# A change to a kernel

A Trainium2 kernel in raw Bass. Each change is traced through the code before it is run; then its result is given, and at the end why.

## The inputs

From the reference program:

~~~python
D_MODEL = 1024
BATCH = 1
SEQ = 1024
DEPTH = 2
DEC_BATCH = 8
DEC_SEQ = 4
PAST_LEN = 2048
PAGE_SIZE = 128
N_A_LAYERS = DEPTH // 2
N_B_LAYERS = DEPTH - N_A_LAYERS
SSM_GROUP = 16
SSM_GROUPS = D_MODEL // SSM_GROUP
SSM_STATE = 64
DT_MIN = 1e-3
DT_MAX = 1e-1
HEAD_DIM = 64
HEADS_PER_BRANCH = D_MODEL // HEAD_DIM
KV_HEADS_PER_BRANCH = 4
Q_PER_KV = HEADS_PER_BRANCH // KV_HEADS_PER_BRANCH
BRANCHES = ((128, 1), (512, 4), (2048, 16))
N_BRANCH = len(BRANCHES)
Q_WIDTH = N_BRANCH * HEADS_PER_BRANCH * HEAD_DIM
KV_WIDTH = N_BRANCH * 2 * KV_HEADS_PER_BRANCH * HEAD_DIM
ATTN_OUT = HEADS_PER_BRANCH * HEAD_DIM
D_FF = 4 * D_MODEL
ROPE_THETA = 10000.0
NORM_EPS = 1e-6
MAX_Q_BLOCK = 128
kernel_name = "yoco_s5_dilated_swa_decode_step"
~~~

The reference program's inputs, by name, type and shape:

~~~text
x_prompt: float32 [1, 1024, 1024]
x_sample: float32 [8, 4, 1024]
cache_kv_w128: float32 [8, 128, 2, 4, 64]
cache_kv_w512: float32 [8, 512, 2, 4, 64]
cache_kv_w2048: float32 [8, 2048, 2, 4, 64]
state_ssm_re: float32 [1, 8, 64, 64]
state_ssm_im: float32 [1, 8, 64, 64]
norm_mix: float32 [2, 1024]
norm_ffn: float32 [2, 1024]
ssm_a_re: float32 [1, 64, 64]
ssm_a_im: float32 [1, 64, 64]
ssm_log_dt: float32 [1, 64]
ssm_b_re: float32 [1, 64, 64, 16]
ssm_b_im: float32 [1, 64, 64, 16]
ssm_c_re: float32 [1, 64, 16, 64]
ssm_c_im: float32 [1, 64, 16, 64]
ssm_d: float32 [1, 1024]
w_glu: float32 [1, 1024, 2048]
kv_norm: float32 [1024]
w_kv: float32 [1024, 1536]
w_q: float32 [1, 1024, 3072]
w_o: float32 [1, 1024, 1024]
w_up: float32 [2, 1024, 4096]
w_down: float32 [2, 4096, 1024]
final_norm: float32 [1024]
~~~

## The kernel

This version passes the check below. Parts that the changes do not touch are left out, as marked.

~~~python
import concourse.bass as bass
from concourse import mybir
from contextlib import ExitStack
F32 = mybir.dt.float32
F32R = mybir.dt.float32r
ACT = mybir.ActivationFunctionType
ALU = mybir.AluOpType
AX = mybir.AxisListType
D = 1024
SEQ = 1024
NS, TS = 8, 4
NSMP = NS * TS
NT = SEQ + NSMP
KT = D // 128
TG, TW = 3, NT // 3
G, PST, GC = 64, 64, 16
NQ = G // 2
L = 8
NCH = SEQ // L
FF = 4 * D
HD = 64
NKV = 4
EPS = 1e-6
BR = ((128, 1), (512, 4), (2048, 16))
NTT = SEQ // 128
NEG = -1.0e30
H_AT = 0
RS_AT = H_AT + KT * NT * 4
TMP_AT = RS_AT + NT * 4
SMALL_AT = TMP_AT + 2 * NT * 4
# ... lines 31 to 33 left out
HIDL_AT = HIDH_AT + 4 * NT * 4
RAW_AT = HIDL_AT + 4 * NT * 4
# ... lines 36 to 38 left out
class Signals:
    def __init__(self, m, phase):
        self.m, self.phase = m, phase
    def __call__(self, name):
        sem = self.m.nc.alloc_semaphore(name=f"{self.phase}_{name}")
        self.m.used.append(sem)
        return sem
# ... lines 46 to 61 left out
        self.ps = ctx.enter_context(nc.psum_tensor("PS", [128, 8, 512], F32))
        self.h = self.at("H", [128, KT, NT], F32, H_AT)
        self.rs = self.at("RS", [128, NT], F32, RS_AT)
        self.tmp = self.at("TMP", [128, 2, NT], F32, TMP_AT)
        self.ident = self.at("IDENT", [128, 128], F32, SMALL_AT)
        self.ones = self.at("ONES", [128, 128], F32R, SMALL_AT + 512)
        self.gain = self.at("GAIN", [128, 7, KT], F32, SMALL_AT + 1024)
# ... lines 69 to 71 left out
        self.hidh = self.at("HIDH", [128, 4, NT], F32R, HIDH_AT)
        self.hidl = self.at("HIDL", [128, 4, NT], F32R, HIDL_AT)
        self.raw = self.at("RAW", [128, 2, 2048], F32, RAW_AT)
        self.wh = self.at("WH", [128, 2, 2048], F32R, WH_AT)
        self.wl = self.at("WL", [128, 2, 2048], F32R, WL_AT)
# ... lines 77 to 80 left out
    def at(self, name, shape, dt, offset):
        return self.nc.alloc_sbuf_tensor_at(name, shape, dt, offset=self.base + offset)
    def dram(self, name, shape):
        return self.nc.dram_tensor(name, shape, F32).ap()
class Ahead:
    def __init__(self, nc, m, sig, loads):
        self.nc, self.m, self.loads = nc, m, loads
        self.w_in, self.w_hi, self.w_lo = [sig("w_in0"), sig("w_in1")], sig("w_hi"), sig("w_lo")
        self.per_slot = 16 * len([s for s, _, _ in loads if s == 0])
    def load(self, sp, slot=None):
        for at, dst, src in self.loads:
            if slot is None or at == slot:
                sp.dma_start(dst, src).then_inc(self.w_in[at], 16)
    def hi(self, act, slot=None):
        for s in range(2) if slot is None else (slot,):
            act.wait_ge(self.w_in[s], self.per_slot)
            self.nc.scalar.activation(self.m.wh[:, s, :], self.m.raw[:, s, :], ACT.Copy).then_inc(self.w_hi, 1)
    def lo(self, dve, slot=None):
        for s in range(2) if slot is None else (slot,):
            dve.wait_ge(self.w_hi, s + 1)
            self.nc.vector.tensor_tensor(self.m.wl[:, s, :], self.m.raw[:, s, :], f32(self.m.wh[:, s, :]),
                                         ALU.subtract).then_inc(self.w_lo, 1)
G_MIX0, G_MIX1, G_FFN0, G_FFN1, G_KV, G_FIN, G_SKIP = range(7)
def f32(ap):
    return ap.bitcast(F32)
class Norm:
    def __init__(self, nc, m, gain, at, frees=0, sums=0):
# ... lines 108 to 110 left out
        self.x_free, self.x_hi, self.x_lo, self.squared, self.gathered, self.parts, self.summed, self.mean, self.final = m.norm_signals
        self.nc, self.m, self.gain, self.n = nc, m, gain, m.norms
        m.norms += 1
        self.at8, self.at7, self.at2, self.frees, self.sums = KT * self.n, (KT - 1) * self.n, 2 * self.n, frees, sums
        self.sq = m.at(f"SQ{self.n}", [128, 2, NT], F32, at)
        self.sqr = m.at(f"SQR{self.n}", [128, 2, NT], F32R, at)
    def hi(self, act, k):
        scale = 1.0 if self.gain is None else self.m.gain[:, self.gain, k:k + 1]
        self.nc.scalar.activation(self.m.xh[:, k, :], self.m.h[:, k, :], ACT.Copy, scale=scale).then_inc(self.x_hi, 1)
# ... lines 120 to 130 left out
    def square(self, act, k):
        if k >= 2:
            act.wait_ge(self.gathered, self.at7 + k - 1)
        self.nc.scalar.activation(self.sq[:, 0 if k else 1, :], self.m.h[:, k, :], ACT.Square).then_inc(self.squared, 1)
    def gather(self, dve, k):
        if k == 0:
            return
        dve.wait_ge(self.squared, self.at8 + k + 1)
        if k >= 2:
            dve.wait_ge(self.gathered, self.at7 + k - 1)
        self.nc.vector.tensor_tensor(self.sq[:, 1, :], self.sq[:, 1, :], self.sq[:, 0, :], ALU.add).then_inc(self.gathered, 1)
    def split_sum(self, dve):
        dve.wait_ge(self.gathered, self.at7 + KT - 1)
        self.nc.vector.tensor_copy(self.sqr[:, 0, :], self.sq[:, 1, :]).then_inc(self.parts, 1)
        dve.wait_ge(self.parts, self.at2 + 1)
        self.nc.vector.tensor_tensor(self.sqr[:, 1, :], self.sq[:, 1, :], f32(self.sqr[:, 0, :]), ALU.subtract).then_inc(self.parts, 1)
# ... lines 147 to 153 left out
def product(nc, m, bank, wh, wl, xh, xl, kn, sem, ready=None, freed=None, ts=range(TG)):
    for k in range(kn):
        if ready:
            ready(k)
        for t in ts:
            c = slice(t * TW, (t + 1) * TW)
            out = m.ps[:, bank + t, 0:TW]
            nc.tensor.matmul(out, wh(k), xh[:, k, c], start=(k == 0), stop=False)
            nc.tensor.matmul(out, wh(k), xl[:, k, c], start=False, stop=False)
        for t in ts:
            c = slice(t * TW, (t + 1) * TW)
            mm = nc.tensor.matmul(m.ps[:, bank + t, 0:TW], wl(k), xh[:, k, c], start=False, stop=(k == kn - 1))
# ... lines 166 to 169 left out
def banks(m, s):
    return m.ps[:, 3 * s:3 * s + 3, 0:TW]
def cols3(ap):
    return ap.rearrange("p (t c) -> p t c", t=TG)
def mlp_ahead(nc, m, phase, w_up):
    up_v = w_up.rearrange("(k p) n -> p k n", p=128)
    return Ahead(nc, m, Signals(m, phase), [(j, m.raw[:, j, :].rearrange("p (k n) -> p k n", k=KT),
                                             up_v[:, :, 256 * j:256 * j + 256]) for j in range(2)])
def mlp_phase(nc, m, block, phase, ahead, norm, free, w_up, w_down, tail):
    NC_ = FF // 512
    up_v = w_up.rearrange("(k p) n -> p k n", p=128)
    down_v = w_down.rearrange("(k p) n -> p k n", p=128)
    sig = Signals(m, phase)
    w_in, w_hi, w_lo, done = ahead.w_in, ahead.w_hi, ahead.w_lo, sig("done")
# ... lines 184 to 190 stand in the diff
            src = up_v[:, :, bass.ds(c * 512 + 256 * j, 256)]
            dst = raw.rearrange("p (k n) -> p k n", k=KT)
        else:
            src = down_v[:, bass.ds(c * 4, 4), 512 * (j - 2):512 * (j - 1)]
            dst = raw.rearrange("p (k n) -> p k n", k=4)
        sp.dma_start(dst, src).then_inc(w_in[j % 2], 16)
    def is_last(c):
        return isinstance(c, int) and c == NC_ - 1
    @block.sync
    def _(sp):
        def body(c):
            for j in range(4):
                if is_last(c) and j >= 2:
                    continue
                sp.wait_ge(w_lo, 4 * c + j + 1)
                load(sp, c + (j + 2) // 4, (j + 2) % 4)
        peeled(sp, NC_, body)
        tail.load(sp)
    @block.scalar
    def _(act):
        def split_hi(c, j):
            act.wait_ge(w_in[j % 2], 16 * (2 * c + j // 2) + 16)
            nc.scalar.activation(m.wh[:, j % 2, :], m.raw[:, j % 2, :], ACT.Copy).then_inc(w_hi, 1)
        def body(c):
            for j in range(4):
                if j < 2:
                    for i in (2 * j, 2 * j + 1):
                        act.wait_ge(done, 12 * c + i + 1)
                        if i or not isinstance(c, int) or c:
                            act.wait_ge(sq, 4 * c + i)
# ... lines 221 to 223 left out
                        nc.scalar.activation(m.hidh[:, i, :], m.tmp[:, 0, :], ACT.Square).then_inc(hid_hi, 1)
# ... lines 225 to 228 left out
                act.wait_ge(done, 12 * c + USED[j])
# ... lines 230 to 232 left out
    def _(dve):
        def split_lo(c, j):
            dve.wait_ge(w_hi, 4 * c + j + 1)
            nc.vector.tensor_tensor(m.wl[:, j % 2, :], m.raw[:, j % 2, :], f32(m.wh[:, j % 2, :]),
                                    ALU.subtract).then_inc(w_lo, 1)
        def mean(part):
            dve.wait_ge(norm.summed, norm.sums + part + 1)
            if part == 0:
                ins = nc.vector.tensor_scalar(m.rs[:, 0:SEQ].rearrange("p (b n) -> p b n", b=2), m.ps[:, 6:8, :], 1.0 / D, EPS,
                                              ALU.mult, ALU.add)
            else:
                ins = nc.vector.tensor_scalar(m.rs[:, SEQ:NT], m.ps[:, 6, 0:NSMP], 1.0 / D, EPS, ALU.mult, ALU.add)
            ins.then_inc(norm.mean, 1)
        norm.split_sum(dve)
        def body(c):
            first = isinstance(c, int) and c == 0
            for j in range(4):
                if j < 2:
                    for i in (2 * j, 2 * j + 1):
                        dve.wait_ge(relu, 4 * c + i + 1)
                        if i or not first:
                            dve.wait_ge(hid_lo, 4 * c + i)
                        nc.vector.tensor_tensor(m.tmp[:, 1, :], m.tmp[:, 0, :], m.tmp[:, 0, :],
                                                ALU.mult).then_inc(sq, 1)
                        dve.wait_ge(sq, 4 * c + i + 1)
                        dve.wait_ge(hid_hi, 4 * c + i + 1)
                        nc.vector.tensor_tensor(m.hidl[:, i, :], m.tmp[:, 1, :], f32(m.hidh[:, i, :]),
                                                ALU.subtract).then_inc(hid_lo, 1)
                        if first and i in (1, 2):
                            mean(i - 1)
                else:
                    for i in range(4):
                        f = 4 * (j - 2) + i
# ... lines 266 to 271 stand in the diff
                        else:
                            dve.wait_ge(added, 8 * c - 7 + f)
                        hv = cols3(m.h[:, f, :])
                        nc.vector.tensor_tensor(hv, banks(m, f % 2), hv, ALU.add).then_inc(added, 1)
                        if is_last(c):
                            tail.dve(dve, f)
                if is_last(c) and j >= 2:
                    continue
                split_lo(c + (j + 2) // 4, (j + 2) % 4)
            if first:
                nc.vector.reciprocal(m.rs[:], m.rs[:]).then_inc(inverse, 1)
        peeled(dve, NC_, body)
    @block.tensor
    def _(pe):
        def body(c):
            first = isinstance(c, int) and c == 0
            for j in range(4):
                pe.wait_ge(w_lo, 4 * c + j + 1)
                wh, wl = m.wh[:, j % 2, :], m.wl[:, j % 2, :]
                if j < 2:
                    for i in (2 * j, 2 * j + 1):
# ... lines 293 to 296 left out
                        else:
                            pe.wait_ge(added, 8 * c - 1 + i)
                        o = 128 * (i % 2)
                        product(nc, m, 3 * (i % 2), lambda k: wh[:, 256 * k + o:256 * k + o + 128],
                                lambda k: wl[:, 256 * k + o:256 * k + o + 128], m.xh, m.xl, KT, done,
                                (lambda k: norm.ready(pe, k)) if first and i == 0 else None)
                        if first and i == 1:
                            norm.sum_up(pe, [(m.ps[:, 6, :], 0), (m.ps[:, 7, :], 512)])
                        if first and i == 2:
                            pe.wait_ge(norm.mean, norm.sums + 1)
                            norm.sum_up(pe, [(m.ps[:, 6, 0:NSMP], SEQ)])
                else:
                    for i in range(4):
                        f = 4 * (j - 2) + i
                        if f < 2:
                            pe.wait_ge(relu, 4 * c + 3 + f)
# ... lines 313 to 318 stand in the diff
                            for t in range(TG):
                                q = slice(t * TW, (t + 1) * TW)
                                w = wh[:, 512 * k + o:512 * k + o + 128]
                                out = m.ps[:, 3 * (f % 2) + t, 0:TW]
                                nc.tensor.matmul(out, w, m.hidh[:, k, q], start=(k == 0), stop=False)
                                nc.tensor.matmul(out, w, m.hidl[:, k, q], start=False, stop=False)
                            for t in range(TG):
                                q = slice(t * TW, (t + 1) * TW)
                                mm = nc.tensor.matmul(m.ps[:, 3 * (f % 2) + t, 0:TW],
                                                      wl[:, 512 * k + o:512 * k + o + 128],
                                                      m.hidh[:, k, q], start=False, stop=(k == 3))
                        mm.then_inc(done, 1)
        peeled(pe, NC_, body)
def mix_blocks(w, b, gated):
    wv = w.rearrange("(k p) n -> p k n", p=128)
    if gated:
        return [(0, wv[:, :, bass.ds(b * 128 + D, 128)]), (128, wv[:, :, bass.ds(b * 128, 128)])]
    return [(0, wv[:, :, bass.ds(b * 256, 256)])]
def mix_ahead(nc, m, phase, w, gated):
    sig = Signals(m, phase)
# ... lines 339 to 341 left out
def mix_product_phase(nc, m, block, phase, w, gated, ahead, norm, w_next, before=None, ready=None):
    NB = KT if gated else KT // 2
    sig = Signals(m, phase)
    w_in, w_hi, w_lo = ahead.w_in, ahead.w_hi, ahead.w_lo
    done, added = sig("done"), sig("added")
# ... lines 347 to 363 left out
    def _(sp):
        def body(c):
            for s in range(2):
                sp.wait_ge(w_lo, 2 * c + s + 1)
# ... lines 368 to 373 left out
    def _(act):
        def split_hi(b2, s):
            act.wait_ge(w_in[s], per_load * b2 + per_load)
            nc.scalar.activation(m.wh[:, s, :], m.raw[:, s, :], ACT.Copy).then_inc(w_hi, 1)
        def body(c):
            for s in range(2):
                if gated:
                    act.wait_ge(done, 4 * c + 2 * s + 1)
# ... lines 382 to 384 left out
                if last(c) and s:
                    for k in range(KT):
                        if k < KT - 1:
                            act.wait_ge(norm.x_free, norm.frees + k + 1)
                        else:
                            act.wait_ge(done, 2 * NB)
                        act.wait_ge(added, k + 1)
# ... lines 392 to 395 left out
                else:
                    act.wait_ge(done, 4 * c + 2 * s + 2)
# ... lines 398 to 403 left out
    def _(dve):
        def split_lo(n, s):
            dve.wait_ge(w_hi, n + 1)
            nc.vector.tensor_tensor(m.wl[:, s, :], m.raw[:, s, :], f32(m.wh[:, s, :]),
                                    ALU.subtract).then_inc(w_lo, 1)
        def add_gated(c, s):
            dve.wait_ge(gate, 2 * c + s + 1)
            dve.wait_ge(done, 4 * c + 2 * s + 2)
            if s or not isinstance(c, int) or c:
                dve.wait_ge(added, 2 * c + s)
# ... lines 414 to 417 left out
            nc.vector.tensor_tensor(hv, hv, m.tmp[:, 1, :], ALU.add).then_inc(added, 1)
        def add(c, s, i):
            dve.wait_ge(done, 4 * c + 2 * s + i + 1)
            hv = m.h[:, bass.ds(4 * c + 2 * s + i, 1), :].rearrange("p a (t n) -> p (a t) n", t=TG)
            nc.vector.tensor_tensor(hv, banks(m, i), hv, ALU.add).then_inc(added, 1)
# ... lines 423 to 447 left out
    def _(pe):
        def body(c):
            first = isinstance(c, int) and c == 0
            for s in range(2):
                pe.wait_ge(w_lo, 2 * c + s + 1)
                wh, wl = m.wh[:, s, :], m.wl[:, s, :]
                for i in range(2):
                    if s or not first:
                        if not gated:
                            pe.wait_ge(added, 4 * c + 2 * s + i - 1)
# ... lines 458 to 504 left out
        at = m.at
# ... lines 506 to 565 left out
        sig = Signals(m, "s5")
# ... lines 567 to 573 left out
        self.squared, self.rs_step, self.root, self.u_rows, self.u_smp, self.u_zero, self.b_zero = (
            sig(n) for n in ("squared", "rs_step", "root", "u_rows", "u_smp", "u_zero", "b_zero"))
# ... lines 576 to 594 left out
def s5_phase(nc, m, block, s, f, a, outs, ahead):
    ps = m.ps
    S = lambda i: s.scr[:, i, :]
# ... lines 598 to 612 left out
    def _(sp):
        sp.dma_start(m.ident[:], a["c_ident"]).then_inc(f.ident_in, 16)
# ... lines 615 to 640 left out
    def _(pool):
# ... lines 642 to 653 left out
        step = Chain(pool, f.rs_step)
        for x in range(2):
            rs = s.rsq[:, :, set_of(x)]
# ... lines 657 to 661 left out
            pool.wait_ge(f.root, 2 * x + 2)
# ... lines 663 to 673 left out
        def load_x(u):
            t, half = unit(u)
            src = xp[:, t, :] if t < L else xs_rows
            pool.dma_start(s.xr_of(u)[0:h_rows(u), :], src[:, 512 * half:512 * half + 512]).then_inc(f.xr_in[u % 4], 16)
# ... lines 678 to 697 left out
    def _(act):
        def square(t):
# ... lines 700 to 704 left out
            nc.scalar.activation(s.junk[:, t % 2], s.xt[:, t, :], ACT.Square, accum_out=s.rsq[:, 0, TS + t:TS + t + 1]).then_inc(f.squared, 1)
        def root(x):
            act.wait_ge(f.rs_step, 5 * x + 1)
            rs = s.rsq[:, :, set_of(x)]
            nc.scalar.activation(rs[:, 1], rs[:, 0], ACT.Ln).then_inc(f.root, 1)
            act.wait_ge(f.root, 2 * x + 1)
            nc.scalar.activation(rs[:, 3], rs[:, 1], ACT.Exp, scale=-0.5).then_inc(f.root, 1)
        def scale_samples():
            act.wait_ge(f.rs_step, 5)
            us = s.urs[:, TS * GC:TS * GC + G * TS * GC].rearrange("n (g t c) -> n g t c", t=TS, c=GC)
            for t in range(TS):
                nc.scalar.activation(us[:, :, t, :], s.sxt[:, t, :].rearrange("p (g c) -> p g c", c=GC), ACT.Copy,
                                     scale=s.rsq[0:NS, 1, t:t + 1]).then_inc(f.u_smp, 1)
        def scale_rows(lo, n):
            for t in range(lo, lo + n):
                nc.scalar.activation(s.ur[:, :, t, :], s.xt[:, t, :].rearrange("p (g c) -> p g c", c=GC), ACT.Copy,
                                     scale=s.rsq[:, 1, TS + t:TS + t + 1]).then_inc(f.u_rows, 1)
# ... lines 722 to 743 left out
        nc.scalar.activation(S(3), S(2), ACT.Exp).then_inc(f.act_v, 1)
        act.wait_ge(f.step_v, 2)
        nc.scalar.activation(S(5), S(4), ACT.Exp).then_inc(f.act_v, 1)
        act.wait_ge(f.step_v, 9)
        nc.scalar.activation(S(8), S(7), ACT.Sin).then_inc(f.act_v, 1)
        nc.scalar.activation(S(9), S(7), ACT.Sin, scale=0.5).then_inc(f.act_v, 1)
# ... lines 750 to 755 left out
        for r, half in enumerate((slice(0, 64), slice(64, 128))):
            for i in range(2):
                src = ps[half, 2 + 2 * i:4 + 2 * i, :].rearrange("p b (q r c) -> p (b q) r c", r=2, c=GC)[:, :, r, :]
                nc.scalar.activation(s.cri[half, i], src, ACT.Copy, scale=-1.0 if i else 1.0).then_inc(f.c_kept, 1)
        act.wait_ge(f.h_t, 1)
        nc.scalar.activation(s.h0[:].rearrange("p i n q -> p (i n q)"), ps[:, 1, :], ACT.Copy)
        nc.scalar.activation(m.gain[:].rearrange("p a k -> p (a k)")[:, 0:48], ps[:, 7, 0:48], ACT.Copy).then_inc(f.c_kept, 1)
# ... lines 763 to 817 left out
        for k in range(KT + 1):
            if k == 6:
                ahead.hi(act, 1)
            if k < KT:
                for r in range(2):
                    if k in OWN_KEPT:
                        act.wait_ge(f.summed, 2 * (k - OWN_KEPT[0]) + r + 1)
                        src = y_view(k, r)
                    else:
                        act.wait_ge(f.y_done, k + 1)
                        src = ps[:, 2 * (k % 3) + r, :].rearrange("p (x t c) -> p x t c", x=4, c=GC)
# ... lines 829 to 834 left out
    def _(dve):
        step = Chain(dve, f.step_v)
# ... lines 837 to 858 left out
        src = S(6)
        for part in PI_PARTS:
            step(nc.vector.scalar_tensor_tensor(out=S(7), in0=S(10), scalar=-part, in1=src, op0=ALU.mult, op1=ALU.add))
            src = S(7)
# ... lines 863 to 964 left out
        after, tt = s.states(1), s.xtmp
# ... lines 966 to 988 left out
        def low(k):
            dve.wait_ge(f.x_hi, k + 1)
            nc.vector.tensor_tensor(m.xl[:, k, SEQ:NT], s.gs[:, k], f32(m.xh[:, k, SEQ:NT]), ALU.subtract)
            nc.vector.tensor_tensor(m.xl[:, k, 0:SEQ], bank4(6, 2), f32(m.xh[:, k, 0:SEQ]), ALU.subtract).then_inc(f.x_lo, 1)
# ... lines 993 to 1028 left out
    def _(pe):
# ... lines 1030 to 1034 left out
        tr(ps[0:32, 0, 96:128], s.dgr[:, 0, :], m.ident[0:NQ, 0:NQ]).then_inc(f.row_t, 1)
# ... lines 1036 to 1051 left out
        tr(ps[:, 7, 0:48], s.grows[:], m.ident[0:48, 0:48]).then_inc(f.h_t, 1)
# ... lines 1053 to 1172 left out
        for k in range(KT):
            for t in range(TS):
                for x in range(4):
                    rows = slice(32 * x, 32 * x + 32)
# ... lines 1177 to 1216 left out
        at = m.at
# ... lines 1218 to 1232 left out
        self.wh = at("AWH", [128, 2, KT, 128], F32R, RAW_AT + 8192)
        self.wl = at("AWL", [128, 2, KT, 128], F32R, RAW_AT + 16384)
# ... lines 1235 to 1304 left out
def kept_tiles(b):
    return [t for t in range(NTT) if b == 2 or (b == 1 and t % 2 == 1) or (b == 0 and t == 7)]
# ... lines 1307 to 1309 left out
class ColTiles:
    def __init__(self, nc, m, s, sig, a):
# ... lines 1312 to 1314 left out
        self.w_in, self.w_g, self.w_hi, self.w_lo = [sig("w_in0"), sig("w_in1")], sig("w_g"), sig("w_hi"), sig("w_lo")
# ... lines 1316 to 1323 left out
            lo = 1024 * b + 256 * g + 128 * (kind - 1)
            sp.dma_start(dst, self.wq[:, :, lo:lo + 128]).then_inc(self.w_in[c % 2], 16)
    def loaded(self, c):
        return sum(32 if i % 3 == 0 else 16 for i in range(c % 2, c + 1, 2))
    def scale(self, dve, c):
        gain = self.m.gain[:, G_KV if c % 3 == 0 else G_MIX1, :].unsqueeze(2).to_broadcast([128, KT, 128])
        dve.wait_ge(self.w_in[c % 2], self.loaded(c))
        self.nc.vector.tensor_tensor(self.s.raw[:, c % 2], self.s.raw[:, c % 2], gain, ALU.mult).then_inc(self.w_g, 1)
    def hi(self, act, c):
        act.wait_ge(self.w_g, c + 1)
        self.nc.scalar.activation(self.s.wh[:, c % 2], self.s.raw[:, c % 2], ACT.Copy).then_inc(self.w_hi, 1)
    def lo(self, dve, c):
        dve.wait_ge(self.w_hi, c + 1)
# ... lines 1337 to 1342 stand in the diff
        for c in range(2):
            sp.wait_ge(self.w_lo, 4 * (FF // 512) - 1)
            self.w.load(sp, c)
    def act(self, act, f):
        act.wait_ge(self.norm.final, f + 1)
        self.norm.hi(act, f)
        self.norm.square(act, f)
        if f == 3:
            act.wait_ge(self.w_lo, 4 * (FF // 512))
            self.w.hi(act, 0)
            self.w.hi(act, 1)
    def dve(self, dve, f):
        m = self.m
        dve.wait_ge(self.inverse, 1)
        dve.wait_ge(self.added, FF // 512 * KT - KT + f + 1)
        self.nc.vector.tensor_tensor(m.h[:, f, :], m.h[:, f, :], m.rs[:], ALU.mult).then_inc(self.norm.final, 1)
        if f:
            self.norm.gather(dve, f - 1)
        self.norm.lo(dve, f)
        if f == 1:
            self.w.scale(dve, 0)
            self.w.scale(dve, 1)
# ... lines 1365 to 1367 left out
        if f == KT - 1:
            self.norm.gather(dve, f)
class Mixing:
# ... lines 1371 to 1373 left out
        sig = Signals(m, "mi")
# ... lines 1375 to 1377 left out
        self.ex, self.exd, self.step, self.made, self.turned, self.kept = (sig(n) for n in ("ex", "exd", "step", "made", "turned", "kept"))
        self.weighed, self.added = sig("weighed"), sig("added")
        self.rows_in, self.row_hi, self.rows, self.sel_made = sig("rows_in"), sig("row_hi"), sig("rows"), sig("sel_made")
# ... lines 1381 to 1388 left out
    def load_maxima(self, eng, g, sem):
# ... lines 1390 to 1393 left out
        for r in range(8):
            src = s.mld[g].rearrange("(r i) b t c -> r b t i c", r=8)[r, 0]
            eng.dma_start(s.ml3[:, 0, r].rearrange("p x h -> p (x h)"), src).then_inc(sem, 16)
            src = s.mld[g].rearrange("(e i) b (q h) c -> e b q h i c", e=2, h=2)[r // 4, 1, r % 4]
            eng.dma_start(s.ml3[:, 1, r].rearrange("p x h -> p (x h)"), src).then_inc(sem, 16)
# ... lines 1399 to 1403 left out
    def pool_load(self, pool, w, b):
# ... lines 1405 to 1407 left out
        if b == 0 and w:
            pool.wait_ge(self.added, 2 * w)
        elif b == 1 and w:
            pool.wait_ge(self.x_out, 16 * w)
        elif b == 2:
            pool.wait_ge(self.added, 2 * w + 1)
# ... lines 1414 to 1417 left out
    def pool_store(self, pool, w):
        pool.wait_ge(self.added, 2 * w + 2)
# ... lines 1420 to 1428 left out
        step = Chain(dve, self.step, 6 * g)
# ... lines 1430 to 1434 left out
    def act_exp(self, act, g):
        act.wait_ge(self.ex, g + 1)
        self.nc.scalar.activation(self.s.cc[:, 4:7], self.s.cc[:, 1:4], ACT.Exp).then_inc(self.exd, 1)
# ... lines 1438 to 1440 left out
        step = Chain(dve, self.step, 6 * g + 2)
# ... lines 1442 to 1455 left out
    def act_keep(self, act, g, src):
        if g:
            act.wait_ge(self.ct_out, 16 * g)
        self.nc.scalar.activation(self.s.ct[:], src, ACT.Copy).then_inc(self.kept, 1)
# ... lines 1460 to 1464 left out
    def dve_add(self, dve, w, b):
        dve.wait_ge(self.weighed, 3 * w + b + 1)
        if b == 2:
            dve.wait_ge(self.added, 2 * w + 1)
        acc = self.s.cb[:, w % 2]
        self.nc.vector.tensor_tensor(acc, acc, self.s.cb[:, (w + 1) % 2], ALU.add).then_inc(self.added, 1)
# ... lines 1471 to 1476 left out
    def pool_rows(self, pool, g, free, count):
        pool.wait_ge(self.ct_out, 16 * (g + 1))
        pool.wait_ge(free, count)
        rows = self.s.cd[g].rearrange("(k r) i -> k (r i)", r=8)
        for e in range(2):
            for y, n in ((0, 12), (12, 12), (24, 8)):
                pool.dma_start(self.s.cr_raw[32 * e + y:32 * e + y + n, :], rows[0:n, 512 * e:512 * e + 512]).then_inc(self.rows_in, 16)
# ... lines 1484 to 1488 left out
    def dve_choice(self, dve):
        nc, s, ident = self.nc, self.s, self.m.ident
        for r in (slice(0, 32), slice(32, 64)):
            c = r.start
            nc.vector.tensor_tensor(s.sel1[r, :], ident[r, c:c + 12], ident[r, c + 12:c + 24], ALU.add).then_inc(self.sel_made, 1)
# ... lines 1494 to 1498 left out
    def dve_rows(self, dve, g):
# ... lines 1500 to 1503 left out
        self.nc.vector.scalar_tensor_tensor(out=s.cr[:], in0=f32(s.cr[:]), scalar=s.low_rows[:, 0:1], in1=s.cr_raw[:], op0=ALU.mult, op1=ALU.add).then_inc(self.rows, 1)
# ... lines 1505 to 1515 left out
    def pe_spread(self, pe, p):
        w, b = 4 + p // 3, p % 3
        pair = 2 * b + w % 2
        pe.wait_ge(self.rows, w // 2 - 1)
        for e in range(2):
            if p:
                pe.wait_ge(self.taken, 2 * p - 1 + e)
            rows = slice(32 * e, 32 * e + 24)
            self.nc.tensor.matmul(self.m.ps[:, self.BANKS[e], :], self.s.sel[rows, pair, :], self.s.cr[rows, :],
                                  start=True, stop=True).then_inc(self.spread, 1)
    def dve_piece(self, dve, p, free, n):
# ... lines 1527 to 1529 left out
        if b == 0:
            dve.wait_ge(free, n)
            if p == 0:
                dve.wait_ge(self.added, 8)
# ... lines 1534 to 1581 left out
class SampleKeys:
    def __init__(self, nc, m, s):
        sig = Signals(m, "sk")
# ... lines 1585 to 1601 left out
        ps = self.m.ps
# ... lines 1603 to 1617 left out
    def keep_act(self, act, c):
        act.wait_ge(self.turned, c + 1)
        dst, src = self.place(c)
        self.nc.scalar.activation(dst, src, ACT.Copy).then_inc(self.kept[0], 1)
    def keep_dve(self, dve, c):
        dve.wait_ge(self.turned, c + 1)
        dst, src = self.place(c)
        self.nc.vector.tensor_copy(dst, src).then_inc(self.kept[1], 1)
    def zero_queries(self, pool, b, zero):
        pool.dma_start(self.s.qbl[:, b], zero.to_broadcast([128, 2 * NSMP * 32])).then_inc(self.qb_zero, 16)
# ... lines 1628 to 1636 left out
def attention_phase(nc, m, block, s, a, outs, w, norm, mlp, mix, keys_s):
    ps = m.ps
# ... lines 1639 to 1649 left out
    sig = Signals(m, "at")
    root, rs_step, rope_made, turned_by = sig("root"), sig("rs_step"), sig("rope_made"), sig("turned_by")
# ... lines 1652 to 1661 left out
    def _(sp):
        for k in range(KT):
            if k == KT - 1:
                sp.wait_ge(mlp.done, FF // 512 * 12)
# ... lines 1666 to 1669 left out
        for c in range(36):
            if c + 2 < 36:
                sp.wait_ge(w.w_lo, c + 1)
# ... lines 1673 to 1740 left out
    def _(act):
# ... lines 1742 to 1798 left out
        act.wait_ge(norm.mean, norm.sums + 1)
        nc.scalar.activation(m.tmp[:, 1, :], m.tmp[:, 0, :], ACT.Ln).then_inc(root, 1)
        act.wait_ge(root, 1)
        nc.scalar.activation(s.rsv[:], m.tmp[:, 1, :], ACT.Exp, scale=-0.5).then_inc(root, 1)
# ... lines 1803 to 1822 left out
    def _(dve):
# ... lines 1824 to 1847 left out
        def rotate(c):
# ... lines 1849 to 1851 left out
            rows = slice(0, 64) if kind == 0 else slice(0, 128)
            if kind == 0:
# ... lines 1854 to 1860 left out
                nc.vector.tensor_tensor(by_tile(qb[64:128, 0:SEQ], b, 1), by_tile(qa[64:128, 0:SEQ], b, 0),
                                        by_tile(s.rsv[64:128, 0:SEQ], b, 0), ALU.mult).then_inc(v_moved, 1)
            dve.wait_ge(swapped[c % 2], swaps(c))
            nc.vector.tensor_tensor(qa[rows], qa[rows], s.rope[rows, 0], ALU.mult)
            nc.vector.tensor_tensor(qb[rows], qb[rows], s.rope[rows, 1], ALU.mult).then_inc(rotated, 1)
# ... lines 1866 to 1872 left out
            if kind:
                nc.vector.tensor_tensor(by_tile(s.qt[:, n % 2, kind - 1], b, 1), xa, xb, ALU.add)
                nc.vector.tensor_tensor(s.qs[:, b, 2 * g + kind - 1], qa[:, SEQ:NT], qb[:, SEQ:NT], ALU.add).then_inc(roped, 1)
            else:
# ... lines 1877 to 1880 left out
                nc.vector.tensor_tensor(s.kn[k0:k0 + 64, g // 2, b], qa[rows, SEQ:NT], qb[rows, SEQ:NT], ALU.add).then_inc(roped, 1)
# ... lines 1882 to 1895 left out
        def maxima(u):
# ... lines 1897 to 1902 left out
            for r in range(4):
                nc.vector.tensor_tensor_reduce(
                    out=s.ssb[:, u % 2, r, 0:k], in0=ps[:, 3 + r % 2, 256 * (r // 2):256 * (r // 2) + k], in1=mask,
                    scale=1.0, scalar=-3.0e38, op0=ALU.add, op1=ALU.max, accum_out=s.mx[:, u % 2, r:r + 1]).then_inc(ttr, 1)
# ... lines 1907 to 1916 left out
        dve.wait_ge(norm.summed, norm.sums + 1)
        nc.vector.tensor_scalar(cols3(m.tmp[:, 0, :]), banks(m, 1), 1.0 / D, EPS, ALU.mult, ALU.add).then_inc(norm.mean, 1)
# ... lines 1919 to 1940 left out
    def _(pe):
        def project(i):
# ... lines 1943 to 1946 left out
            elif i == 0:
                pe.wait_ge(mlp.added, FF // 512 * KT - 1)
# ... lines 1949 to 1961 left out
            else:
                c = 3 * n + ("kv", "q0", "q1").index(kind)
                x = j - (0, 3, 7)[c % 3]
                if x == 0:
                    pe.wait_ge(w.w_lo, c + 1)
                lo, z = CHUNKS[x]
                for k in range(KT):
                    if i == 0:
                        norm.ready(pe, k)
                    wh, wl = s.wh[:, c % 2, k], s.wl[:, c % 2, k]
# ... lines 1972 to 2036 left out
def sample_phase(nc, m, block, s, a, mix, wo, keys_s):
    ps = m.ps
    sig = Signals(m, "sm")
# ... lines 2040 to 2053 left out
    def _(sp):
# ... lines 2055 to 2092 left out
        for k in range(4):
            sp.dma_start(s.xf[:, k, 0:SEQ], s.xd[k]).then_inc(x_in, 16)
# ... lines 2095 to 2100 left out
    def _(pool):
        pool.wait_ge(s.maxed, N_STEPS)
        nc.gpsimd.memset(s.snt[:, 16 * NSMP:], 0.0).then_inc(new_zero, 1)
# ... lines 2104 to 2112 left out
    def _(act):
# ... lines 2114 to 2126 left out
        nc.scalar.activation(s.snt[:, 0:16 * NSMP], ps[0:96, 4, :], ACT.Copy).then_inc(new_kept, 1)
# ... lines 2128 to 2160 left out
        for k in range(KT):
# ... lines 2162 to 2165 left out
            nc.scalar.activation(m.xl[:, k, 0:SEQ], result(k), ACT.Copy).then_inc(x_hi, 1)
# ... lines 2167 to 2169 left out
        nc.scalar.activation(m.xl[:, :, SEQ:NT], s.at_s[:], ACT.Copy).then_inc(s_hi, 1)
        wo.hi(act, 1)
    @block.vector
    def _(dve):
        dve.wait_ge(s.scores, N_STEPS)
        dve.wait_ge(s.pv, N_STEPS)
        def place(u):
            g, t = u // 4, u % 4
            dve.wait_ge(picked, u + 1)
            for e in range(2):
                src = ps[64 * e:64 * e + 64, 6:8, :].rearrange("p b c -> p (b c)")[:, 256:528].rearrange("p (j c) -> p j c", j=2)
                src = src[:, :, 0:128].rearrange("p j (n h r) -> p r j n h", n=4, r=2)[:, :, :, :, 2 * e:2 * e + 2]
# ... lines 2182 to 2185 left out
        def low(k):
            dve.wait_ge(x_hi, k + 1)
            nc.vector.tensor_tensor(m.xh[:, k, 0:SEQ], result(k), f32(m.xl[:, k, 0:SEQ]), ALU.subtract).then_inc(x_lo, 1)
# ... lines 2189 to 2197 left out
        def norm_p(u):
            dve.wait_ge(expd, u + 1)
            nc.vector.reciprocal(s.sst[:, 3, u:u + 1], s.sst[:, 2, u:u + 1]).then_inc(rec, 1)
# ... lines 2201 to 2242 left out
        nc.vector.tensor_tensor(m.xh[:, :, SEQ:NT], s.at_s[:], f32(m.xl[:, :, SEQ:NT]), ALU.subtract).then_inc(s_lo, 1)
        wo.lo(dve, 1)
    @block.tensor
    def _(pe):
# ... lines 2247 to 2285 left out
        def turn_p(u):
# ... lines 2287 to 2291 left out
            nc.tensor.transpose(ps[0:96, 5, 384:512], s.spr[:, u % 2, 384:480], m.ident[:]).then_inc(p_turned, 1)
# ... lines 2293 to 2320 left out
            pe.wait_ge(kept_p, u + 1)
            nc.tensor.matmul(out, s.spt[0:96, u % 2, 3, :], s.vn[:], start=True, stop=False)
            for b, j in enumerate((0, 1 + t, 5 + t)):
                for n in range(4):
                    mm = nc.tensor.matmul(out[32 * n:32 * n + 32], s.spt[:, u % 2, b, 32 * n:32 * n + 32],
                                          tile(u, n, j, 256, 256), start=False, stop=(b == 2))
            mm.then_inc(pv, 1)
    def choose_last(pe):
        pe.wait_ge(placed, 7)
        pe.wait_ge(kept_o, 8)
        for j in range(2):
            mm = nc.tensor.transpose(ps[:, 6, 256 + 128 * j:384 + 128 * j], s.osb[:, 1, 128 * j:128 * j + 128], m.ident[:])
        mm.then_inc(picked, 1)
# ... lines 2334 to 2356 stand in the diff
    rows_made, turned, kept0, kept1, root, f_step, y_out = (sig(n) for n in (
        "rows_made", "turned", "kept0", "kept1", "root", "f_step", "y_out"))
    yr = m.at("YR", [128, 9, D], F32, XL_AT)
    fs = m.at("FS", [128, 6, 9], F32, SMALL_AT + 1312)
    F = lambda i: fs[:, i, :]
    def rows(t):
        return 128 if t < NTT else NSMP
    @block.tensor
    def _(pe):
        def columns(bank, src, vec):
# ... lines 2367 to 2397 stand in the diff
            nc.scalar.activation(yr[0:n, t, 0:512], ps[0:n, 2 * (t % 3), :], ACT.Copy, scale=fs[0:n, 5, t:t + 1]).then_inc(kept0, 1)
    @block.vector
    def _(dve):
# ... lines 2401 to 2416 stand in the diff
            nc.vector.tensor_scalar(yr[0:n, t, 512:1024], ps[0:n, 1 + 2 * (t % 3), :], fs[0:n, 5, t:t + 1], None,
                                    ALU.mult).then_inc(kept1, 1)
    @block.sync
    def _(sp):
        for t in range(9):
            n = rows(t)
            sp.wait_ge(kept0, t + 1)
            sp.wait_ge(kept1, t + 1)
            dst = outs[0][0].rearrange("(p t) d -> t p d", p=128)[t] if t < NTT else outs[1].rearrange("n t d -> (n t) d")
            sp.dma_start(dst, yr[0:n, t, :]).then_inc(y_out, 16)
        sp.wait_ge(y_out, 16 * 9)
def program(nc, a, outs):
    with ExitStack() as ctx:
        m = Mem(nc, ctx)
        s5, at = S5Mem(m), AttnMem(m)
# ... lines 2432 to 2436 left out
        with nc.Block() as block:
            n0, n1 = Norm(nc, m, G_FFN0, TOP_AT), Norm(nc, m, None, TMP_AT, sums=2)
            n2, n3 = Norm(nc, m, G_FFN1, TOP_AT, frees=KT - 1, sums=3), Norm(nc, m, None, TMP_AT)
# ... lines 2440 to 2442 left out
            w, mix = ColTiles(nc, m, at, Signals(m, "at"), a), Mixing(nc, m, at)
# ... lines 2444 to 2494 left out
~~~

## The check

Each version is built for the chip and then run in the instruction-level simulator with its race detector on. The run must end, and the outputs must be finite and agree with the reference within bounds. A version can fail by a data race, a semaphore race, a deadlock, NaN or inf, wrong values, a read of memory that it has not written, or a refusal by the build. The simulator fills memory that was never written with NaN and refuses most reads of bytes that still belong to an earlier tile.

## Change 1, to the kernel above

~~~diff
--- before.py
+++ after.py
@@ -184,7 +184,8 @@
     relu, sq, hid_hi, hid_lo, added = sig("relu"), sig("sq"), sig("hid_hi"), sig("hid_lo"), sig("added")
     lifted, inverse = sig("lifted"), sig("inverse")
     USED = (2, 4, 8, 12)
-    tail.done, tail.added, tail.w_lo, tail.inverse = done, added, w_lo, inverse
+    thirds = sig("thirds") if tail.by_thirds else None
+    tail.done, tail.added, tail.w_lo, tail.inverse, tail.thirds = done, added, w_lo, inverse, thirds
     def load(sp, c, j):
         raw = m.raw[:, j % 2, :]
         if j < 2:
@@ -266,6 +267,9 @@
                         if first:
                             dve.wait_ge(norm.mean, norm.sums + 2)
                             nc.vector.tensor_tensor(m.h[:, f, :], m.h[:, f, :], m.rs[:], ALU.mult).then_inc(lifted, 1)
+                        if tail.by_thirds and is_last(c) and f == KT - 1:
+                            tail.last_dve(dve, added, 8 * c - 7 + f)
+                            continue
                         dve.wait_ge(done, 12 * c + 4 + f + 1)
                         if first:
                             dve.wait_ge(lifted, f + 1)
@@ -313,6 +317,16 @@
                         else:
                             pe.wait_ge(added, 8 * c + f - 1)
                         o = 128 * i
+                        if tail.by_thirds and is_last(c) and f == KT - 1:
+                            for t in range(TG):
+                                q, out = slice(t * TW, (t + 1) * TW), m.ps[:, 3 * (f % 2) + t, 0:TW]
+                                for k in range(4):
+                                    at = slice(512 * k + o, 512 * k + o + 128)
+                                    nc.tensor.matmul(out, wh[:, at], m.hidh[:, k, q], start=(k == 0), stop=False)
+                                    nc.tensor.matmul(out, wh[:, at], m.hidl[:, k, q], start=False, stop=False)
+                                    mm = nc.tensor.matmul(out, wl[:, at], m.hidh[:, k, q], start=False, stop=(k == 3))
+                                mm.then_inc(thirds, 1)
+                            continue
                         for k in range(4):
                             if f == 0:
                                 pe.wait_ge(hid_lo, 4 * c + k + 1)
@@ -1337,6 +1351,7 @@
         self.nc.vector.tensor_tensor(self.s.wl[:, c % 2], self.s.raw[:, c % 2], f32(self.s.wh[:, c % 2]),
                                      ALU.subtract).then_inc(self.w_lo, 1)
 class AttnTail:
+    by_thirds = False
     def __init__(self, nc, m, w, norm):
         self.nc, self.m, self.w, self.norm = nc, m, w, norm
     def load(self, sp):
@@ -2334,23 +2349,47 @@
     s.choose_last, s.kept_groups = choose_last, [(keys_s.kept[x], keys_s.before(max(c for c in keys_s.of(7) if keys_s.by_dve(c) == x)))
                                                  for x in range(2)]
 class FinalTail:
+    by_thirds = True
     def __init__(self, nc, m, norm):
         self.nc, self.m, self.norm = nc, m, norm
         self.yf = m.at("YF", [128, KT, NT], F32, XH_AT)
-        self.gained = Signals(m, "fin")("gained")
+        self.sq7 = m.at("SQ7", [128, NT], F32, RAW_AT)
+        self.sums = m.at("SUMS", [128, SEQ + 128], F32, TMP_AT + NT * 4)
+        sig = Signals(m, "fin")
+        self.gained, self.third_in, self.third_sq = sig("gained"), sig("third_in"), sig("third_sq")
     def load(self, sp):
         pass
     def act(self, act, f):
+        if f == KT - 1:
+            act.wait_ge(self.w_lo, FF // 128)
+            for t in range(TG):
+                c = slice(t * TW, (t + 1) * TW)
+                act.wait_ge(self.third_in, t + 1)
+                self.nc.scalar.activation(self.sq7[:, c], self.m.h[:, f, c], ACT.Square).then_inc(self.third_sq, 1)
+            return
         act.wait_ge(self.added, FF // 512 * KT - KT + f + 1)
         self.norm.square(act, f)
     def dve(self, dve, f):
         dve.wait_ge(self.added, FF // 512 * KT - KT + f + 1)
+        if f:
+            self.norm.gather(dve, f - 1)
         self.nc.vector.tensor_scalar(self.yf[:, f, :], self.m.h[:, f, :], self.m.gain[:, G_FIN, f:f + 1], None,
                                      ALU.mult).then_inc(self.gained, 1)
-        if f:
-            self.norm.gather(dve, f - 1)
-        if f == KT - 1:
-            self.norm.gather(dve, f)
+    def last_dve(self, dve, added, count):
+        f = KT - 1
+        dve.wait_ge(added, count)
+        for t in range(TG):
+            c = slice(t * TW, (t + 1) * TW)
+            dve.wait_ge(self.thirds, t + 1)
+            h = self.m.h[:, f, c]
+            self.nc.vector.tensor_tensor(h, self.m.ps[:, 3 * (f % 2) + t, 0:TW], h, ALU.add).then_inc(self.third_in, 1)
+            if t == 0:
+                self.norm.gather(dve, f - 1)
+        for t in range(TG):
+            c = slice(t * TW, (t + 1) * TW)
+            dve.wait_ge(self.third_in, t + 1)
+            self.nc.vector.tensor_scalar(self.yf[:, f, c], self.m.h[:, f, c], self.m.gain[:, G_FIN, f:f + 1], None,
+                                         ALU.mult).then_inc(self.gained, 1)
 def final_phase(nc, m, block, outs, tail):
     ps, norm, yf = m.ps, tail.norm, tail.yf
     sig = Signals(m, "fin")
@@ -2367,31 +2406,39 @@
             for t in range(NTT):
                 nc.tensor.matmul(ps[:, bank, t:t + 1], src[:, 128 * t:128 * t + 128], vec, start=True, stop=True)
             nc.tensor.matmul(ps[:, bank, 8:9], src[:, NT - 128:NT], vec, start=True, stop=True)
-            mm = nc.tensor.matmul(ps[0:NSMP, bank, 8:9], src[:, SEQ:NT], vec, start=True, stop=True)
-            mm.then_inc(rows_made, 1)
+            return nc.tensor.matmul(ps[0:NSMP, bank, 8:9], src[:, SEQ:NT], vec, start=True, stop=True)
+        def open_columns(bank, src, vec):
+            for t in (8, *range(NTT)):
+                nc.tensor.matmul(ps[:, bank, t:t + 1], src[:, 128 * t:128 * t + 128], vec, start=(t == 8), stop=False)
+        def more_columns(bank, src, vec, t):
+            n = rows(t)
+            return nc.tensor.matmul(ps[0:n, bank, t:t + 1], src[:, 128 * t:128 * t + n], vec, start=False, stop=(t == NTT - 1))
         def turn(t):
             n, b = rows(t), 2 * (t % 3)
             for k in range(KT):
                 mm = nc.tensor.transpose(ps[0:n, b + k // 4, 128 * (k % 4):128 * (k % 4) + 128], yf[:, k, 128 * t:128 * t + n], m.ident[:])
             mm.then_inc(turned, 1)
         pe.wait_ge(tail.inverse, 1)
-        columns(7, m.rs, m.ident[:, 0:1])
-        pe.wait_ge(tail.gained, KT)
+        columns(7, m.rs, m.ident[:, 0:1]).then_inc(rows_made, 1)
+        pe.wait_ge(norm.gathered, norm.at7 + KT - 2)
+        open_columns(6, tail.sums, f32(m.ones[:, 0:1]))
+        for t in (0, 1, 2, 3, 4, 5, 6, 8, 7):
+            if t in (0, 2, 5):
+                pe.wait_ge(tail.third_sq, (0, 2, 5).index(t) + 1)
+            mm = more_columns(6, tail.sq7, f32(m.ones[:, 0:1]), t)
+        mm.then_inc(rows_made, 1)
+        pe.wait_ge(tail.gained, KT + TG - 1)
         for t in range(3):
             turn(t)
-        pe.wait_ge(norm.gathered, norm.at7 + KT - 1)
-        columns(6, norm.sq[:, 1], f32(m.ones[:, 0:1]))
         for t in range(3, 9):
             pe.wait_ge(kept0, t - 2)
             pe.wait_ge(kept1, t - 2)
             turn(t)
     @block.scalar
     def _(act):
-        act.wait_ge(f_step, 4)
-        nc.scalar.activation(F(2), F(1), ACT.Ln).then_inc(root, 1)
-        act.wait_ge(root, 1)
-        nc.scalar.activation(F(3), F(2), ACT.Exp, scale=-0.5).then_inc(root, 1)
-        act.wait_ge(f_step, 9)
+        act.wait_ge(f_step, 5)
+        nc.scalar.activation(F(2), F(1), ACT.Sqrt).then_inc(root, 1)
+        act.wait_ge(f_step, 10)
         for t in range(9):
             n = rows(t)
             act.wait_ge(turned, t + 1)
@@ -2401,16 +2448,17 @@
         step = Chain(dve, f_step)
         dve.wait_ge(rows_made, 1)
         step(nc.vector.tensor_copy(F(0), ps[:, 7, 0:9]))
+        step(nc.vector.tensor_tensor(F(4), F(0), F(0), ALU.mult))
+        step(nc.vector.tensor_scalar(F(4), F(4), 1.0 / D, None, ALU.mult))
         dve.wait_ge(rows_made, 2)
-        step(nc.vector.tensor_tensor(F(1), ps[:, 6, 0:9], F(0), ALU.mult))
-        step(nc.vector.tensor_tensor(F(1), F(1), F(0), ALU.mult))
-        step(nc.vector.tensor_scalar(F(1), F(1), 1.0 / D, EPS, ALU.mult, ALU.add))
-        dve.wait_ge(root, 2)
+        step(nc.vector.tensor_tensor(F(1), ps[:, 6, 0:9], F(4), ALU.mult))
+        step(nc.vector.tensor_scalar(F(1), F(1), EPS, None, ALU.add))
+        dve.wait_ge(root, 1)
+        step(nc.vector.reciprocal(F(3), F(2)))
         step(nc.vector.tensor_tensor(F(4), F(3), F(3), ALU.mult))
-        step(nc.vector.tensor_tensor(F(4), F(4), F(1), ALU.mult))
-        step(nc.vector.tensor_scalar(F(4), F(4), -0.5, 1.5, ALU.mult, ALU.add))
-        step(nc.vector.tensor_tensor(F(3), F(3), F(4), ALU.mult))
-        step(nc.vector.tensor_tensor(F(5), F(3), F(0), ALU.mult))
+        step(nc.vector.scalar_tensor_tensor(out=F(4), in0=F(4), scalar=-0.5, in1=F(1), op0=ALU.mult, op1=ALU.mult))
+        step(nc.vector.scalar_tensor_tensor(out=F(4), in0=F(4), scalar=1.5, in1=F(3), op0=ALU.add, op1=ALU.mult))
+        step(nc.vector.tensor_tensor(F(5), F(4), F(0), ALU.mult))
         for t in range(9):
             n = rows(t)
             dve.wait_ge(turned, t + 1)
~~~

### Trace

1. Hunks in order.
- `mlp_phase`: new semaphore `thirds`.
- DVE and PE, last c, f=7: `last_dve`; matmuls regrouped per third into banks 3..5, incrementing `thirds` and no longer `done`.
- `AttnTail.by_thirds = False`: first MLP unchanged.
- `FinalTail`: new `SQ7` at RAW_AT, `SUMS` at `TMP_AT + NT*4`, semaphores `third_in`, `third_sq`; `gather(7)` removed; `gather(f-1)` moved before `yf`.
- `final_phase` PE: bank 6 becomes one accumulation group over `SUMS` and `SQ7`, issued before `turn(0..2)`.
- ACT and DVE: Sqrt plus reciprocal replace Ln/Exp; steps recounted.

2. Counts with c=7, NT=1056, TW=352.
- `done` now ends at 95. `act.wait_ge(done, 12*c + USED[j])` with j=3 would ask 96 at c=7. The DVE body skips its split under `is_last(c) and j >= 2`; the ACT lines around that wait (225 to 228) are left out. The printed wait for 96 in the attention phase belongs to the first MLP.
- `added` ends at 63. `last_dve` waits 8*7-7+7 = 56. PE at f=7 waits 8*7+7-1 = 62, the add of f=5, the last reader of banks 3..5. `act` and `dve` for f≤6 ask at most 56+6+1 = 63. All reachable.
- `gained`: 7 + 3 = 10 = `KT + TG - 1`.
- `w_lo`: 2 from `Ahead`, 4 for each of c=0..6, 2 at c=7, total 32 = `FF // 128`.

3. `gather` chain. `square(k)` runs for k=0..6, and `gather(k)` runs for k=1..6, with `gather(6)` inside `last_dve` at t=0. `gathered` reaches at7+6 = `at7 + KT - 2`, which PE waits for. `gather(6)` waits `squared` ≥ at8+7, met by `square(6)`, which waits `gathered` ≥ at7+5 from `dve(6)`. No cycle forms: `dve(6)` precedes `last_dve`.

4. Does the `SQ7` write collide with weights in RAW? It covers RAW bytes 0..4224, slot 0. The last read of slot 0 is `split_lo` at c=7, j=0 (`w_lo` 31), and ACT waits for 32. `FinalTail.load` is `pass`, so no DMA follows. PE reads third by third: tiles 0,1 (columns 0..255) after `third_sq` 1; tiles 2..4 (to 639, below 704) after 2; tiles 5,6,8,7 after 3. Every column read has been squared.

5. Bank hazards in `last_dve`. Each third reads bank 3+t after `thirds` ≥ t+1, while PE writes only other banks. The `yf` write waits `third_in`. Does `turn(0..2)` overwrite banks 0..5 too early? `gained` ≥ 10 follows `third_in` 3 and `added` 63, so all reads of those banks are complete. Bank 6 was last read by `mean(1)` at c=0; later DVE adds and PE's waits on `added` put that read before the new writes.

6. What does `open_columns` read? The order is t=8,0..7, and `src[:, 128*t:128*t+128]` at t=8 is columns 1024..1151 of `SUMS`, which is [128, 1152] fp32 = 4608 bytes. `SUMS` starts at `TMP_AT + 4224`. That is `sq[:, 1]` of n3, `Norm(nc, m, None, TMP_AT)`, which is 1056 columns and ends at `TMP_AT + 8448` = `SMALL_AT`. Columns 1056..1151 are therefore bytes SMALL_AT..SMALL_AT+384, which is `IDENT[:, 0:96]`.

7. Who wrote those bytes? `sp.dma_start(m.ident[:], a["c_ident"])` fills IDENT on all 128 partitions in the S5 phase. PE's own transposes use it from then on, and no printed line rewrites it. The bytes are finite and the access stays inside the declared shape of `SUMS`. Columns 0..1055 come from `square(0)` and the gathers, closed by the wait in step 3.

8. Under which name? No instruction writes `SUMS`; the bytes are written as `SQ3` and `IDENT`. Is that a read of bytes belonging to an earlier tile? The printed code shows how placed tensors alias: `SQ` and `SQR` share one offset, `split_sum` writes `self.sqr[:, 1, :]` over `self.sq[:, 1, :]`, and `YF`, `YR`, `AWH` overlay others. In those printed cases the reading name is also the writing name, so they do not settle it. All come from `alloc_sbuf_tensor_at` at fixed offsets in raw Bass, with no pool handing out slots. How the simulator treats a cross-name read of placed tensors is not printed, and the Trainium skill does not say. This remains the open risk.

9. Accumulation in bank 6. The Trainium skill, page "PSUM — Partial Sum Buffer", states that the first-matmul flag clears the written bits of the whole bank on the quadrants written, and that later matmuls overwrite where the bit is clear and add where it is set.
- t=8 with `start=True` has M=128: it clears all four quadrants and writes column 8.
- t=0..7 with `start=False` find clear bits and overwrite their columns.
- `more_columns` adds to each column; t=8 adds on partitions 0..31 only.
- The columns are disjoint and there is one start, which is the idiom the page allows.
- No transpose targets bank 6 or 7, since b + k//4 ≤ 5.
- Partitions 32..127 of column 8 hold column sums of the identity, about 1.0. They are finite and unused, because `rows(8)` = 32.

10. Flags. `stop=True` falls only on t=7, the last matmul issued, and it carries `rows_made` 2. The same page says matmuls complete in program order and that the last flag has no effect. Whether the builder checks groups per column is not printed. Operands: `SUMS` and `SQ7` are F32 in SBUF, `vec` is an F32 bitcast, and both start at partition 0.

11. Final arithmetic. The steps are copy (1), F0² (2), /D (3), times sums (4), +EPS (5). ACT waits 5 and writes F2 = sqrt(F1). After `root` 1 come reciprocal (6), F3² (7), -0.5·F3²·F1 (8), (that+1.5)·F3 (9), times F0 (10). ACT waits 10. This is the same Newton step as before: y(1.5 − 0.5·x·y²), with x = sums·F0²/D + EPS. F1 is positive on every partition, so Sqrt and the reciprocal are finite. The Trainium skill, page "ScalarE: Activation LUTs", warns of the loose sqrt budget; the Newton step squares that error. The write of F4 at step 7 follows its read at step 4 through `Chain`, whose body is left out.

12. DVE neighbours. `gather(f-1)` and the `yf` write touch different tensors. The read of bank 7 waits `rows_made` 1 while PE writes bank 6; the bank 6 read waits 2 while PE transposes into banks 0..5.

13. Weighing. No printed line gives a certain fault: counts match, banks are separate, and the accumulation follows the written bits. Possible faults: a check on the group flags, the ACT wait for `done` 96 if none of the lines left out skips it, and a refusal of the `SUMS` read. The riskiest new access is that read at t=8, which runs into IDENT; its ordering is closed by `pe.wait_ge(norm.gathered, norm.at7 + KT - 2)` and its tail bytes by the early IDENT load. The forecast is a pass, with a refused read the likeliest alternative.

Verdict before the run: it passes the check (chance of passing: 62 in 100).

### Result

The version read memory that it had not written, or went out of bounds.

~~~text
RuntimeError: Attempt to read data for sbuf tensor SUMS_2548 (id: 141) accessed memory that's potentially conflicting with
  - IDENT_52 (line 82, 
~~~

## Trying a fix

Steps 6 and 8 found it: `SUMS_2548`, 1152 columns wide, runs 96 columns into `IDENT_52` when `open_columns` reads t=8. Line 82 is the shared allocation in `at`; the message is cut there. The repair is to read only `SQ3`'s own 1056 columns and still fill column 8 on every partition.

~~~diff
--- before.py
+++ after.py
@@ -2355,5 +2355,4 @@
         self.yf = m.at("YF", [128, KT, NT], F32, XH_AT)
         self.sq7 = m.at("SQ7", [128, NT], F32, RAW_AT)
-        self.sums = m.at("SUMS", [128, SEQ + 128], F32, TMP_AT + NT * 4)
         sig = Signals(m, "fin")
         self.gained, self.third_in, self.third_sq = sig("gained"), sig("third_in"), sig("third_sq")
@@ -2409,6 +2408,8 @@
             return nc.tensor.matmul(ps[0:NSMP, bank, 8:9], src[:, SEQ:NT], vec, start=True, stop=True)
         def open_columns(bank, src, vec):
-            for t in (8, *range(NTT)):
-                nc.tensor.matmul(ps[:, bank, t:t + 1], src[:, 128 * t:128 * t + 128], vec, start=(t == 8), stop=False)
+            for t in range(NTT):
+                nc.tensor.matmul(ps[:, bank, t:t + 1], src[:, 128 * t:128 * t + 128], vec, start=(t == 0), stop=False)
+            for x in range(4):
+                nc.tensor.matmul(ps[32 * x:32 * x + 32, bank, 8:9], src[:, SEQ:NT], vec, start=False, stop=False)
         def more_columns(bank, src, vec, t):
             n = rows(t)
@@ -2422,5 +2423,5 @@
         columns(7, m.rs, m.ident[:, 0:1]).then_inc(rows_made, 1)
         pe.wait_ge(norm.gathered, norm.at7 + KT - 2)
-        open_columns(6, tail.sums, f32(m.ones[:, 0:1]))
+        open_columns(6, norm.sq[:, 1], f32(m.ones[:, 0:1]))
         for t in (0, 1, 2, 3, 4, 5, 6, 8, 7):
             if t in (0, 2, 5):
~~~

Every opening read now stays in `SQ3`, the name that wrote the bytes. The t=0 start covers 128 partitions and clears bank 6 once; four 32-partition matmuls then fill column 8, and `more_columns` adds only on its first 32 rows. Semaphore counts are unchanged. New risk lies in these narrow fp32 outputs at partitions 32, 64 and 96, and in group flags that close only on column 7. A pass is likelier than not. Chance of passing: 82 in 100.

The patched version passed the check.

The run confirms that reading `norm.sq[:, 1]` within its 1056 columns ends the refusal, and that one start at t=0 serves all nine columns; it was not run on a chip. The patch only quiets the check: by the code the outputs did not depend on the bytes of `IDENT` in the refused read. It adds three matmuls. `F(1)` reads partitions 32..127 of column 8, but `fs[0:n, 5, t:t + 1]` never uses them; no run shows whether they could have been left unfilled.

## Why change 1 failed

The rule comes from the check: the simulator refuses most reads of bytes that still belong to another tensor, and the run shows that this holds for tensors placed with `alloc_sbuf_tensor_at`. Before the change, `columns(6, norm.sq[:, 1], ...)` read under the writer's name and stayed inside with `NT - 128:NT`.

By the code only the checker objects: the identity sums are finite and reach no output (not run on a chip).

The trace in hindsight. Steps 6 to 8 reached the place and left it open. Step 8 treated the outcome as unknown: "How the simulator treats a cross-name read of placed tensors is not printed". The check's description does print that most reads of bytes that still belong to an earlier tile are refused. Step 8 allowed without support that this might cover only pool slots, although it had noted that in the printed overlays the reading name is also the writing name. Step 13 then closed the tail bytes "by the early IDENT load", taking finite and ordered as sufficient; that load is what makes the bytes `IDENT`'s. Its sentence "No printed line gives a certain fault" was false: the declaration of `SUMS` and its read at t=8 are both printed in the diff.

The wait for `done` 96 is not reached at c=7: `done` ends at 95, and the patched version passes with those lines untouched. The patched version also keeps the single `stop` on t=7, so the check accepts these group flags. Step 9's overwrite on clear bits is borne out for columns 1..7, which follow the t=0 start without a start of their own. No run shows whether a read of `SUMS` that stayed within the bytes of `SQ3` would have been refused.

To carry over. When a change declares a new tensor at a fixed SBUF offset over existing ones and reads it, list the instructions that write those bytes under the new name and compare its extent with the next offset. If any byte that is read was last written under another name, expect the simulator to refuse the read, as it does most such reads, even when the bytes are finite and ordered.
